# A change to a kernel

A Trainium2 kernel in Tile. Each change is traced through the code before it is run; then its result is given, and at the end why.

## The inputs

From the reference program:

~~~python
D_MODEL = 1024
BATCH = 1
SEQ = 2048
DEPTH = 1
D_MIX = D_MODEL
RWKV_WIDTH = D_MIX // 2
RWKV_HEAD_DIM = 64
RWKV_HEADS = RWKV_WIDTH // RWKV_HEAD_DIM
DECAY_LORA = 64
ICLR_LORA = 64
GATE_LORA = 128
GLA_V_WIDTH = D_MIX - RWKV_WIDTH
GLA_HEADS = 4
GLA_DV = GLA_V_WIDTH // GLA_HEADS
GLA_DK = GLA_DV // 2
GLA_K_WIDTH = GLA_HEADS * GLA_DK
GLA_GATE_LORA = 16
GLA_TAU = 16.0
GLA_CHUNK = 16
N_GROUPS = 4
EXPERTS_PER_GROUP = 8
N_EXPERTS = N_GROUPS * EXPERTS_PER_GROUP
TOP_K = 2
D_EXPERT = 512
MOE_BLOCK = 128
RMS_EPS = 1e-6
RWKV_GN_EPS = 64e-5
RWKV_SPLITS = (RWKV_WIDTH, RWKV_WIDTH, RWKV_WIDTH, DECAY_LORA, DECAY_LORA, ICLR_LORA, ICLR_LORA, GATE_LORA)
GLA_SPLITS = (GLA_K_WIDTH, GLA_K_WIDTH, GLA_V_WIDTH, GLA_GATE_LORA, GLA_GATE_LORA, GLA_V_WIDTH)
RWKV_COLS = sum(RWKV_SPLITS)
D_IN_PROJ = RWKV_COLS + sum(GLA_SPLITS)
kernel_name = 'bidir_hybrid_rwkv7_gla_hmoe'
~~~

The reference program's inputs, by name, type and shape:

~~~text
x: float32 [1, 2048, 1024]
ln1_w: float32 [1, 1024]
w_in: float32 [1, 1024, 3488]
rw_mu: float32 [1, 1920]
rw_w0_f: float32 [1, 512]
rw_w2_f: float32 [1, 64, 512]
rw_w0_b: float32 [1, 512]
rw_w2_b: float32 [1, 64, 512]
rw_a0_f: float32 [1, 512]
rw_a2_f: float32 [1, 64, 512]
rw_a0_b: float32 [1, 512]
rw_a2_b: float32 [1, 64, 512]
rw_g2: float32 [1, 128, 512]
rw_k_k: float32 [1, 512]
rw_k_a: float32 [1, 512]
rw_r_k: float32 [1, 8, 64]
rw_ln_w: float32 [1, 512]
rw_ln_b: float32 [1, 512]
gla_gw2_f: float32 [1, 16, 256]
gla_gb_f: float32 [1, 256]
gla_gw2_b: float32 [1, 16, 256]
gla_gb_b: float32 [1, 256]
gla_norm_w: float32 [1, 512]
w_out: float32 [1, 1024, 1024]
ln2_w: float32 [1, 1024]
moe_w_coarse: float32 [1, 1024, 4]
moe_b_coarse: float32 [1, 4]
moe_w_fine: float32 [1, 1024, 32]
moe_b_fine: float32 [1, 32]
moe_w_gate: float32 [1, 32, 1024, 512]
moe_w_up: float32 [1, 32, 1024, 512]
moe_w_down: float32 [1, 32, 512, 1024]
ln_f_w: float32 [1024]
~~~

## The kernel

This version passes the check below. Parts that the changes do not touch are left out, as marked.

~~~python
# ... lines 1 to 5 stand in the diff
from concourse._compat import with_exitstack
from concourse.masks import make_identity
F32 = mybir.dt.float32
F16 = mybir.dt.float16
F32R = mybir.dt.float32r
I32 = mybir.dt.int32
AF = mybir.ActivationFunctionType
ALU = mybir.AluOpType
AX = mybir.AxisListType
PSUM = bass.MemoryType.PSUM
DRAM = bass.MemoryType.DRAM
T = 2048
D = 1024
NT = T // 128
CH = 64
NCH = T // CH
NP = 4
# ... lines 23 to 26 left out
VECS = [("rw_mu", 15), ("rw_w0_f", 4), ("rw_w0_b", 4), ("rw_a0_f", 4),
        ("rw_a0_b", 4), ("rw_k_k", 4), ("rw_k_a", 4), ("rw_r_k", 4), ("rw_ln_w", 4),
        ("rw_ln_b", 4), ("gla_gb_f", 2), ("gla_gb_b", 2), ("gla_norm_w", 4), ("ln2_w", 8)]
NV = sum(n for _, n in VECS)
VOFF = {}
_o = 0
for _n, _c in VECS:
    VOFF[_n] = _o
    _o += _c
@with_exitstack
def tile_kernel(ctx, tc, I, out, dbg=None, stop=99):
    nc = tc.nc
# ... lines 39 to 45 stand in the diff
    sVT = dram.tile([NT, 128, 512], F32, name="sVT")
    sY = dram.tile([NT, 128, NP, 128], F32, name="sY")
    sW = dram.tile([NP, 2, 2, 64, 1024], F32, name="sW")
    sQ = dram.tile([NP, 2, 2, 64, 1024], F32, name="sQ")
    sLT = dram.tile([8, 128, 4, 256], F16, name="sLT")
    sGQ = dram.tile([NT, 128, 4, 256], F32, name="sGQ")
    sGV = dram.tile([NT, 128, 512], F32, name="sGV")
    sGL = dram.tile([64, T], F32, name="sGL")
    sGM = dram.tile([128, 4, NT, 2], F32, name="sGM")
    sOG = dram.tile([NT, 128, 4, 128], F32, name="sOG")
    sGO = dram.tile([NT, 128, 512], F32, name="sGO")
    sX2 = dram.tile([NT, 128, D], F32, name="sX2")
    sH = dram.tile([T, 2 * D], F16, name="sH")
    sT = dram.tile([2048 + 128, 32], I32, name="sT")
    sYb = dram.tile([2 * T, D], F32, name="sYb")
# ... lines 61 to 67 left out
    fdec = const.tile([128, 2, NP, NCH + 1], F32, name="fdec")
    vec = const.tile([128, NV], F32, name="vec")
    oms = const.tile([128, 15], F32, name="oms")
    kks = const.tile([128, NP], F32, name="kks")
    hm = const.tile([128, 15], F32, name="hm")
    hw0 = const.tile([128, 2, NP], F32, name="hw0")
    ha0 = const.tile([128, 2, NP], F32, name="ha0")
    hka = const.tile([128, NP], F32, name="hka")
    oka = const.tile([128, NP], F32, name="oka")
# ... lines 77 to 83 left out
        V.tensor_scalar(v, ss, scale, eps, op0=ALU.mult, op1=ALU.add)
        S.activation(y, v, AF.Sqrt)
        V.reciprocal(y, y)
        V.scalar_tensor_tensor(u, y, v, y, op0=ALU.mult, op1=ALU.mult)
        V.tensor_scalar(u, u, -0.5, 1.5, op0=ALU.mult, op1=ALU.add)
        V.tensor_tensor(y, y, u, op=ALU.mult)
        return y
    pool = lambda name, bufs=1, **kw: tc.tile_pool(name=name, bufs=bufs, reuse_waits="tile", **kw)
    p4, pxs = ExitStack(), ExitStack()
# ... lines 93 to 97 left out
    def split(wh, wl, src):
        S.activation(wh, src, AF.Copy, scale=SW)
        V.scalar_tensor_tensor(wl, src, SW, wh, op0=ALU.mult, op1=ALU.subtract)
    def weights(c0, wh, wl, n=128):
        for q in range(2):
            wr = wp.tile([128, 512], F32, name="wr", bufs=3).rearrange("p (k c) -> p k c", c=128)
            nc.sync.dma_start(wr[:, :, :n], I["w_in"][0, q * 512:(q + 1) * 512, c0:c0 + n].rearrange("(k p) c -> p k c", p=128))
            split(wh[:, 4 * q:4 * q + 4, 0:n], wl[:, 4 * q:4 * q + 4, 0:n], wr[:, :, :n])
    wsh = wp.tile([128, 4, 8, 128], F16, name="wsh", bufs=1)
    wsl = wp.tile([128, 4, 8, 128], F16, name="wsl", bufs=1)
    place = iter(range(1 << 20))
    def halves(c0):
        i = next(place) % 4
        weights(c0, wsh[:, i], wsl[:, i])
        return wsh[:, i], wsl[:, i]
    def block(wt, j):
        ps = pp.tile([128, 512], F32, name="ip")
        o = slice(j * 512, (j + 1) * 512)
# ... lines 116 to 121 left out
    def pull(gen, n=1):
        for _ in range(n):
            if next(gen, 0) == 0:
                return True
    pr = ExitStack()
# ... lines 127 to 130 left out
    def stream(cts, fin):
        wts = [halves(ct * 128) for ct in cts]
        old = None
        for j in range(5):
            pf, qt = [], []
            for i in range(3):
                if j < 4:
                    p = lo.tile([128, 514], F32, name=f"pf{i}", bufs=2)
                    q = pch.tile([128, 512], F32, name=f"ch{i}")
                    ps = yield from block(wts[i], j)
                    S.activation(p[:, 1:513], ps, AF.Copy, scale=IS2)
                    S.activation(q, ps, AF.Identity, scale=oms[:, cts[i]:cts[i] + 1])
                    if j == 0:
                        G.memset(p[:, 0:1], 0.0)
                    else:
                        G.tensor_copy(p[:, 0:1], old[0][i][:, 512:513])
                    pf.append(p)
                    qt.append(q)
                if j > 0:
                    po, qo = old[0][i], old[1][i]
                    if j < 4:
                        G.tensor_copy(po[:, 513:514], pf[i][:, 1:2])
                    else:
                        G.memset(po[:, 513:514], 0.0)
                    s = sb.tile([128, 512], F32, name="s")
                    G.tensor_tensor(s, po[:, 0:512], po[:, 2:514], op=ALU.add)
# ... lines 157 to 166 left out
    for d, sg in ((0, 1), (1, -1)):
        for hf in range(2):
            rr = slice(64 * hf, 64 * hf + 64)
            for q, base in ((0, -1), (1, 0)):
                G.affine_select(out=mG[d][rr, 64 * q:64 * q + 64], in_=rmask[rr, 0:64], pattern=[[sg, 64]],
                                compare_op=ALU.is_ge, fill=0.0, base=base, channel_multiplier=-sg)
    rm0 = rmask.rearrange("p (c t) -> p c t", t=CH)[:, :, 0:1]
# ... lines 174 to 177 left out
    def low(j, tiles):
        for i, z in enumerate(tiles[0:2]):
# ... lines 180 to 182 left out
            S.activation(hl[:, 0], z, AF.Copy, scale=LSC)
# ... lines 184 to 189 left out
        S.activation(z, z, AF.Tanh, scale=0.5)
        V.tensor_scalar(z, z, 0.5, 0.5, op0=ALU.mult, op1=ALU.add)
        for pi in range(NP):
# ... lines 193 to 195 left out
            S.activation(gs, ps, AF.Copy)
            nc.sync.dma_start(sBG[j * 4:(j + 1) * 4, :, 0, pi, :].rearrange("c p t -> p c t"),
                              gs.rearrange("p (c t) -> p c t", t=128))
    with pool("p0", 2) as p0:
# ... lines 200 to 202 left out
        def x_load(t):
            xts[t] = p0.tile([128, D], F32, name="xt", bufs=NX)
# ... lines 205 to 207 left out
        l1b = p0.tile([128, D], F32, name="l1b", bufs=1)
# ... lines 209 to 211 left out
        for t in range(NT):
# ... lines 213 to 215 left out
            sq = p0.tile([128, D], F32, name="sq", bufs=1)
# ... lines 217 to 220 left out
            o = slice(t * 128, (t + 1) * 128)
            for hf in range(2):
                pt = pm.tile([128, 512], F32, name=f"gr{hf}")
                for k in range(4):
                    c = (hf * 4 + k) * 128
                    P.transpose(pt[:, k * 128:(k + 1) * 128], xt[:, c:c + 128], idf)
                split(xh[:, hf * 4:hf * 4 + 4, o], xl[:, hf * 4:hf * 4 + 4, o], pt.rearrange("p (k t) -> p k t", t=128))
            if t == TV + 1:
                nc.scalar.dma_start(g2, I["rw_g2"][0])
            if t == TL:
                for i, nme in enumerate(("rw_w2_f", "rw_w2_b", "rw_a2_f", "rw_a2_b")):
# ... lines 232 to 234 left out
                    S.activation(lwh[:, i], t_, AF.Copy, scale=SW)
                    V.scalar_tensor_tensor(lwl[:, i], t_[0:64], SW, lwh[0:64, i], op0=ALU.mult, op1=ALU.subtract)
            if t == TV:
                rows = p0.tile([NV, 128], F32, name="vrows", bufs=1)
# ... lines 239 to 246 left out
                V.tensor_scalar(kks, VS("rw_k_k", NP), 256.0, None, op0=ALU.mult)
# ... lines 248 to 256 left out
        for _ in L0:
            pass
    psa = ExitStack()
    sa = psa.enter_context(pool("sa", 2))
    def scan_ops(d, pi, bi, r, k, kk, lt):
        o = slice((bi % 2) * 256, (bi % 2) * 256 + 256)
        cs = slice(pi * 128, (pi + 1) * 128)
        c4 = slice(4 * bi, 4 * bi + 4)
# ... lines 265 to 272 left out
        V.tensor_scalar(L, L, 0.5, 0.5, op0=ALU.mult, op1=ALU.add)
        V.tensor_tensor_scan(L, rmask, L, 0.0, op0=ALU.mult, op1=ALU.add)
        EP = sb.tile([128, 4, CH + 1], F32, name="EP")
        EM = sb.tile([128, 4, CH + 1], F32, name="EM")
        sp = lambda z: z.rearrange("p (c t) -> p c t", t=CH)
        for E, sc in ((EP, -KAP), (EM, KAP)):
            G.memset(E[:, :, 0:1], 1.0)
            S.activation(E[:, :, 1:CH + 1], sp(L), AF.Exp, scale=sc)
        V.tensor_copy(fdec[:, d, pi, bi * 4 + 1:bi * 4 + 5], EP[:, :, CH])
        kd = sb.tile([128, 256], F32, name="kd", bufs=4)
        V.tensor_scalar(kd, ta, hka[:, pi:pi + 1], oka[:, pi:pi + 1], op0=ALU.mult, op1=ALU.add)
        G.tensor_tensor(kd, kd, k[:, o], op=ALU.mult)
        O = sb.tile([128, 4, 4, CH], F32, name="O")
        lo_, hi_ = slice(0, CH), slice(1, CH + 1)
        if d == 0:
            ib, ik, ea, er, eb = 0, 1, EP[:, :, lo_], EP[:, :, hi_], EM[:, :, hi_]
        else:
            ib, ik, ea, er, eb = 1, 0, EM[:, :, hi_], EM[:, :, lo_], EP[:, :, lo_]
        V.scalar_tensor_tensor(O[:, :, ib, :], sp(ta), 1.0, sp(kk[:, o]), op0=ALU.add, op1=ALU.mult)
        V.tensor_tensor(O[:, :, ib, :], O[:, :, ib, :], eb, op=ALU.mult)
# ... lines 293 to 299 stand in the diff
        gt = sa.tile([128, 4, 2, 128], F32, name="gt")
        for hh in range(2):
            rr = slice(64 * hh, 64 * hh + 64)
            pg_ = pm.tile([128, 4, 128], F32, name=f"gr{hh}")
            for c in range(4):
                P.matmul(pg_[:, c, :], O[rr, c, 0:2, :], O[rr, c, 2:4, :], start=True, stop=True)
            V.tensor_tensor(gt[:, :, hh, :], pg_, mG[d][:, None, :].to_broadcast([128, 4, 128]), op=ALU.mult)
        h2 = slice(2 * pi, 2 * pi + 2)
        nc.sync.dma_start(sG[d][c4, :, h2, :].rearrange("c p h t -> p c (h t)"), gt.rearrange("p c h t -> p c (h t)"))
        for bk in range(2):
            r0 = 64 * d + 32 * bk
            nc.sync.dma_start(sW[pi, d, bk, bi * 8:bi * 8 + 8, :].rearrange("b (i j) -> i b j", j=32),
# ... lines 312 to 317 left out
        G.tensor_tensor(bks, O[:, :, 0:2, :].rearrange("p c a t -> p c (a t)"),
                        fdec[:, d, pi, f0:f0 + 4].unsqueeze(2).to_broadcast([128, 4, 128]), op=ALU.mult)
        return bks
    def tokmajor(d, pi, bi, bks):
        c4 = slice(4 * bi, 4 * bi + 4)
# ... lines 323 to 325 left out
        bt = sa.tile([128, 4, 128], F32, name="bt")
        S.activation(bt, pt, AF.Copy)
        nc.sync.dma_start(sBT[d][c4, :, pi, :].rearrange("c p x -> p c x"), bt)
    def inverse(d, pi, go):
        wb = sa.tile([128, 32, 32], F32, name="wb", bufs=1)
        nc.sync.dma_start(wb, sW[pi, d].rearrange("k b (i j) -> (k b) i j", j=32))
        yield
        qb = sa.tile([128, 32, 32], F32, name="qb", bufs=1)
        G.memset(qb, 0.0)
        G.memset(qb.rearrange("p a b -> p (a b)")[:, 0:1024:33], 1.0)
        tb = sa.tile([128, 16 * 16], F32, name="tb", bufs=1)
        if d == 0:
            steps = [(u, slice(0, u), slice(u, 32)) for u in range(31, 0, -1)]
        else:
            steps = [(u, slice(u + 1, 32), slice(0, u + 1)) for u in range(31)]
        for u, ra, ca in steps:
            m, n = ra.stop - ra.start, ca.stop - ca.start
            t_ = tb[:, 0:m * n].rearrange("p (a b) -> p a b", b=n)
            V.tensor_tensor(t_, wb[:, ra, u:u + 1].to_broadcast([128, m, n]), qb[:, u:u + 1, ca].to_broadcast([128, m, n]), op=ALU.mult)
# ... lines 345 to 347 left out
        S.activation(wb.rearrange("p j i -> p i j"), qb, AF.Copy)
# ... lines 349 to 351 left out
        dst = sG[d][:, 64 * d:64 * d + 64, 2 * pi:2 * pi + 2, 0:64]
        for bk in range(2):
            for hh in range(2):
                nc.sync.dma_start(dst[:, 32 * bk:32 * bk + 32, hh, 32 * bk:32 * bk + 32],
                                  qb[64 * bk + hh:64 * bk + 64:2])
        qq = []
        for i in range(2):
            z = sa.tile([128, 16, 32], F32, name=f"q{i}", bufs=1)
            for q in range(4):
                nc.sync.dma_start(z[32 * q:32 * q + 32], sQ[pi, d, i, 16 * q:16 * q + 16].rearrange("b (i j) -> i b j", j=32))
            qq.append(z)
# ... lines 363 to 365 left out
        for i in range(2):
            yield
            ps = pm.tile([128, 16, 32], F32, name="ms")
            for b in range(16):
                for q in range(4):
                    rr = slice(32 * q, 32 * q + 32)
                    P.matmul(ps[rr, b, :], src[0][rr, b, :], src[1][rr, b, :], start=True, stop=True)
            z = sa.tile([128, 16, 32], F32, name="zo", bufs=1)
            S.activation(z, ps, AF.Copy)
            src = (z, qq[1])
        for q in range(4):
            for hh in range(2):
                nc.sync.dma_start(
                    dst[8 * q:8 * q + 8, 32 * d:32 * d + 32, hh, 32 - 32 * d:64 - 32 * d].rearrange("c i j -> i c j"),
                    src[0][32 * q:32 * q + 32].rearrange("i (c h) j -> i c h j", h=2)[:, :, hh, :])
    G.memset(fdec[:, :, :, 0:1], 1.0)
    ready = {}
    def operands(pi):
        def fin(j, tiles):
# ... lines 385 to 399 left out
            S.activation(vt, ps, AF.Copy)
            nc.scalar.dma_start(sVT[j * 4:j * 4 + 4, :, pi * 128:(pi + 1) * 128].rearrange("t p c -> p t c"),
# ... lines 402 to 404 left out
    def gate(h):
        wt = halves(1920 + 1056 + h * 128)
        for j in range(4):
            ps = yield from block(wt, j)
# ... lines 409 to 415 left out
    def decay_low():
        wc = wsh[:, next(place) % 4]
        weights(1920 + 1024, wc[:, :, 0:32], wc[:, :, 32:64], 32)
        for j in range(4):
            ps = pp.tile([128, 512], F32, name="ip")
            o = slice(j * 512, (j + 1) * 512)
            for k in range(8):
                P.matmul(ps[0:64], wc[:, k, 0:64], xh[:, k, o], start=(k == 0), stop=False, skip_group_check=True)
            yield
            for k in range(8):
                P.matmul(ps[0:32], wc[:, k, 0:32], xl[:, k, o], start=False, stop=(k == 7), skip_group_check=True)
# ... lines 427 to 430 left out
    def streams():
        for pi in range(NP):
            yield from operands(pi)
        yield from decay_low()
        for h in range(4):
            yield from gate(h)
# ... lines 437 to 442 left out
    units = [(pi, bi, d) for pi in range(NP) for bi in range(8) for d in range(2)]
    st = {}
    def first(pi, bi, d):
        if d == 0:
            st["lt"] = sb.tile([128, 4, 256], F16, name="lt")
            nc.scalar.dma_start(st["lt"], sLT[bi])
            st["kd"] = []
        k, r, v, kk = ready[pi, bi // 2]
        O, kd = scan_ops(d, pi, bi, r, k, kk, st["lt"])
        st["kd"].append(kd)
        return O
    def bonus(pi, bi, kds):
        k, r, v, kk = ready[pi, bi // 2]
        o = slice((bi % 2) * 256, (bi % 2) * 256 + 256)
        kf, kb = kds
        G.tensor_tensor(kf, kf, kb, op=ALU.add)
# ... lines 459 to 464 left out
    O = first(*units[0])
    for u, (pi, bi, d) in enumerate(units):
        if bi == 0 and d == 0:
            gos.append([sa.tile([128, 16, 32], F32, name=f"go{z}") for z in range(2)])
        kds = st["kd"]
        if u + 1 < len(units):
            On = first(*units[u + 1])
        pull(A)
        bks = gram(d, pi, bi, O, gos[pi][d])
# ... lines 474 to 480 left out
        O = On
# ... lines 482 to 487 left out
    pge = ExitStack()
# ... lines 489 to 500 left out
    def decays(j, pd):
        c4 = slice(4 * j, 4 * j + 4)
        gl = ge.tile([64, 512], F32, name="gl")
        nc.sync.dma_start(gl, sGL[:, j * 512:(j + 1) * 512])
        A_ = ge.tile([128, 4, 512], F32, name="A", bufs=2)
        B_ = ge.tile([128, 4, 512], F32, name="B", bufs=2)
        dec[j] = A_, B_
        gmx = ge.tile([128, 4, 4, 2], F32, name="gmx", bufs=2)
# ... lines 509 to 515 left out
        S.activation(A_, A_, AF.Exp, scale=-1.0)
        yield
        S.activation(A_, A_, AF.Ln, bias=1.0)
        yield
        for i, (tl, d) in enumerate(un):
# ... lines 521 to 527 left out
            else:
                V.tensor_scalar(gmx[:, i, :, 1], a3[:, :, 127], -1.0, None, op0=ALU.mult)
                G.tensor_tensor(b, b, a, op=ALU.subtract)
                src = b3
            V.tensor_copy(gmx[:, i, :, 0], src[:, :, 63])
            V.tensor_tensor(b3, src, gmx[:, i, :, 0:1].to_broadcast([128, 4, 128]), op=ALU.subtract)
            for hh in range(2):
                nc.sync.dma_start(sGM[64 * d:64 * d + 64, 2 * tl + hh, c4], gmx[64 * hh:64 * hh + 64, i])
# ... lines 536 to 541 left out
    for _ in A:
        pull(nxt)
    for _ in nxt:
        pass
    pr.close()
    CAP = 160
    HTB = 1
    NSLOT = 2048 + 128
    wcol = const.tile([128, NT, 2], F32, name="wcol")
    ovl = const.tile([1, 3, 64], I32, name="ovl")
    bcast = lambda a, n: bass.AP(tensor=a.tensor, offset=a.offset, ap=[[0, 128], [1, n]])
    cq = ctx.enter_context(pool("cq", 3))
    p3 = ExitStack()
    c1 = p3.enter_context(pool("c1"))
    cy = p3.enter_context(pool("cy", 2))
    cl = p3.enter_context(pool("cl", 2))
    cw = p3.enter_context(pool("cw", 2))
# ... lines 559 to 590 stand in the diff
                cur["l"] = cy.tile([128, 2, NP, 128], F32, name="yl")
                for d in range(2):
# ... lines 593 to 658 stand in the diff
                nc.sync.dma_start(sY[chunk(d, s) // 2], yt[:, d])
    def post(s, yt):
        bg = cx.tile([128, 2, 2, NP * 128], F32, name="bg")
        for d in range(2):
            nc.scalar.dma_start(bg[:, d], sBG[chunk(d, s) // 2].rearrange("p a q t -> p a (q t)"))
        y2 = yt.rearrange("p d q t -> p d (q t)")
        sq = cx.tile([128, 2, 512], F32, name="sq")
        for d in range(2):
            pm = ps2.tile([128, 512], F32, name="ms")
            P.matmul(pm, bones, y2[:, d], start=True, stop=True)
            yield
            V.scalar_tensor_tensor(y2[:, d], pm, -1.0 / 64, y2[:, d], op0=ALU.mult, op1=ALU.add)
            S.activation(sq[:, d], y2[:, d], AF.Square)
            pv = ps2.tile([128, 512], F32, name="ms")
# ... lines 673 to 677 left out
        S.activation(sq, sq, AF.Exp, scale=-0.5)
        yield
        V.tensor_tensor(y2, y2, sq, op=ALU.mult)
        for pi in range(NP):
            V.tensor_scalar(yt[:, :, pi, :], yt[:, :, pi, :], VC("rw_ln_w", pi), VC("rw_ln_b", pi), op0=ALU.mult, op1=ALU.add)
        yield
        for d in range(2):
            G.tensor_tensor(y2[:, d], y2[:, d], bg[:, d, 1], op=ALU.add)
            V.tensor_tensor(y2[:, d], y2[:, d], bg[:, d, 0], op=ALU.mult)
            todo.append((chunk(d, s) // 2, yt[:, d]))
            yield
    pgb, pgl = ExitStack(), ExitStack()
    f, b = slice(0, 64), slice(64, 128)
    gla = {}
    def gla_in():
# ... lines 693 to 695 left out
        def v_part(t):
            o = slice(t * 128, (t + 1) * 128)
# ... lines 698 to 703 left out
            vs = wp.tile([128, 512], F32, name="wr", bufs=3)
            S.activation(vs, ps, AF.Copy, scale=IS2)
# ... lines 706 to 710 left out
        for t in range(VH):
            yield from v_part(t)
            yield
        wts = [halves(1920 + 256 * ai + 128 * tl) for tl, ai in cols]
        def products(j):
            c4 = slice(4 * j, 4 * j + 4)
            for n, (tl, ai) in enumerate(cols):
                ps = yield from block(wts[n], j)
                for d in range(2):
                    qs = wp.tile([128, 512], F32, name="wr", bufs=3)
                    V.scalar_tensor_tensor(qs, ps, IS2 * (1.0 if ai else 0.125), dec[j][ai][:, 2 * tl + d], op0=ALU.mult, op1=ALU.mult)
                    for hh in range(2):
                        nc.sync.dma_start(
                            sGQ[c4, 64 * d:64 * d + 64, 2 * tl + hh, ai * 128:ai * 128 + 128].rearrange("c p t -> p c t"),
                            qs[64 * hh:64 * hh + 64, :].rearrange("p (c t) -> p c t", t=128))
# ... lines 726 to 728 left out
        for j in range(4):
            nxt = decays(j + 1, ps2) if j < 3 else iter(())
            for _ in products(j):
                pull(nxt)
                yield
            for _ in nxt:
                yield
        pge.close()
        z = next(place) % 4
        assert z == 0
        gb = pgb.enter_context(pool("gb"))
        pgu = ExitStack()
# ... lines 741 to 747 left out
        lo_, hi_ = slice(0, NT - 1), slice(1, NT)
        V.memset(gf, 0.0)
        V.tensor_tensor(gf[f, lo_], gmid[f, hi_], gmid[f, lo_], op=ALU.subtract)
        V.tensor_tensor(gf[f, lo_], gf[f, lo_], gend[f, lo_], op=ALU.add)
        V.tensor_tensor(gf[b, hi_], gmid[b, lo_], gmid[b, hi_], op=ALU.subtract)
        V.tensor_tensor(gf[b, hi_], gf[b, hi_], gend[b, lo_], op=ALU.subtract)
        S.activation(gf, gf, AF.Exp, scale=1.0 / 16)
        V.memset(St[f, 0], 0.0)
        V.memset(St[b, NT - 1], 0.0)
        def keys(t):
# ... lines 758 to 760 left out
            pk = ps2.tile([128, 4, 128], F32, name="ms")
# ... lines 762 to 766 left out
        def forward(t):
            V.tensor_tensor(St[f, t + 1], St[f, t + 1], St[f, t], op=ALU.add)
            V.tensor_tensor(St[f, t + 1], St[f, t + 1], gf[f, t].unsqueeze(2).to_broadcast([64, 4, 128]), op=ALU.mult)
        def parts(t, kr, vs):
            pu = ps2.tile([128, 4, 128], F32, name="ms")
            for h in range(4):
                P.matmul(pu[:, h, :], kr[:, h, :], vs[:, h * 128:(h + 1) * 128], start=True, stop=True)
            if t < NT - 1:
                V.tensor_copy(St[f, t + 1], pu[f])
            if t > 0:
                S.activation(St[b, t - 1], pu[b], AF.Copy)
        done, t = 0, VH
        for z in SEQ:
            if z:
                kr = yield from keys(t)
                vs = yield from v_part(t)
# ... lines 783 to 796 left out
    def gla_out():
# ... lines 798 to 801 left out
        mF = gw.tile([128, 128], F32, name="mF", bufs=1)
        mB = gw.tile([128, 128], F32, name="mB", bufs=1)
        G.affine_select(out=mF, in_=ones, pattern=[[1, 128]], compare_op=ALU.is_ge, fill=0.0, base=0, channel_multiplier=-1)
        G.affine_select(out=mB, in_=ones, pattern=[[-1, 128]], compare_op=ALU.is_ge, fill=0.0, base=0, channel_multiplier=1)
        St, gf = gla["St"], gla["gf"]
        gl2 = {}
        def load(c):
            qk = gw.tile([128, 4, 256], F32, name="qk", bufs=3)
            nc.sync.dma_start(qk, sGQ[c])
            vt = gw.tile([128, 4, 128], F32, name="vf", bufs=3)
            nc.scalar.dma_start(vt, sGV[c].rearrange("p (h v) -> p h v", v=128))
            gl2[c] = qk, vt
        def scores(c):
            if c < NT - 1:
                V.tensor_tensor(St[b, c], St[b, c], St[b, c + 1], op=ALU.add)
                V.tensor_tensor(St[b, c], St[b, c], gf[b, c + 1].unsqueeze(2).to_broadcast([64, 4, 128]), op=ALU.mult)
# ... lines 818 to 826 left out
            ab = gw.tile([128, 4, 128], F32, name="w1", bufs=1)
            V.tensor_tensor(at, pf, mF[:, None, :].to_broadcast([128, 4, 128]), op=ALU.mult)
            V.tensor_tensor(ab, pb, mB[:, None, :].to_broadcast([128, 4, 128]), op=ALU.mult)
            V.tensor_tensor(at, at, ab, op=ALU.add)
            gl2[c] = qk, vt, at
        def mixed(c):
# ... lines 833 to 835 left out
            po = ps2.tile([128, 4, 128], F32, name="ms")
# ... lines 837 to 842 left out
            S.activation(gl2["o"][:, c % 2], po2, AF.Copy)
            gl2[c] = gl2["o"], sq
        def normed(c):
            o2, sq = gl2.pop(c)
            if c % 2 == 1:
                gl2["r"] = gw.tile([128, 2, 512], F32, name="r2", bufs=1)
            r2 = gl2["r"]
            pv = ps2.tile([128, 512], F32, name="ms")
# ... lines 851 to 876 left out
    F, W = [gla_in()], []
    for s in range(NCH // 2 + 2):
        for _ in chain(s):
            for _ in range(FP["gla" in cur]):
                pull_all(F)
            pull_all(W)
            if F or "gla" in cur:
                continue
            cur["gla"] = 1
# ... lines 886 to 890 left out
            G.memset(emp, 4 * T)
            nc.sync.dma_start(sT.rearrange("(p a) e -> p a e", p=128), emp[:, None, :].to_broadcast([128, NSLOT // 128, 32]))
            def out_weights():
                for k in range(8):
                    wr = q1.tile([128, D], F32, name="wor", bufs=2)
# ... lines 896 to 909 left out
            G.iota(io32, pattern=[[1, 32]], base=0, channel_multiplier=0, allow_small_or_imprecise_dtypes=True)
            idt = q1.tile([128, NT, 2], I32, name="idt")
            G.iota(idt, pattern=[[128, NT], [T, 2]], base=0, channel_multiplier=1)
# ... lines 913 to 915 left out
            G.affine_select(out=trih, in_=oneh, pattern=[[1, 128]], compare_op=ALU.is_ge, fill=0.0, base=-1, channel_multiplier=-1)
            V.memset(cnt, 0.0)
            F.append(gla_out())
            W.append(out_weights())
    while F or W:
        pull_all(F)
        pull_all(W)
    pgl.close()
    pgb.close()
    cx = p3.enter_context(pool("cx"))
    qs = p4.enter_context(pool("qs", 2, space=PSUM, side="right"))
    q2 = p4.enter_context(pool("q2", 2, side="right"))
    qr = p4.enter_context(pool("qr", 2, side="right"))
# ... lines 929 to 935 stand in the diff
        nc.sync.dma_start(dbg["sMX"], sGO.rearrange("c p (h t) -> c p h t", h=4))
        p3.close()
        pp2.close()
        return
    def first_max(src, mx, io, n, w, g):
        eq = qr.tile([128, GR4, 8], F32, name="eq")[:, 0:g, 0:n]
        V.tensor_tensor(eq, src, mx.unsqueeze(2).to_broadcast([128, g, n]), op=ALU.is_lt)
        V.scalar_tensor_tensor(eq, eq, 64.0, io[:, None, 0:n].to_broadcast([128, g, n]), op0=ALU.mult, op1=ALU.add)
        ix = qr.tile([128, GR4], F32, name=f"ix{w}")[:, 0:g]
        V.tensor_reduce(ix, eq, axis=AX.X, op=ALU.min)
        oh = qr.tile([128, GR4, 8], F32, name=f"oh{w}")[:, 0:g, 0:n]
        V.tensor_tensor(oh, io[:, None, 0:n].to_broadcast([128, g, n]), ix.unsqueeze(2).to_broadcast([128, g, n]), op=ALU.is_equal)
        return oh, ix
    def route(t0, lg, g):
        bc = lambda z, n: z.unsqueeze(2).to_broadcast([128, g, n])
        c, f = lg[:, :, 0:4], lg[:, :, 4:36]
        cm = qr.tile([128, GR4], F32, name="cm")[:, 0:g]
        V.tensor_reduce(cm, c, axis=AX.X, op=ALU.max)
        ec = qr.tile([128, GR4, 4], F32, name="ec")[:, 0:g]
        V.tensor_tensor(ec, c, bc(cm, 4), op=ALU.subtract)
        S.activation(ec, ec, AF.Exp)
        pg = qr.tile([128, GR4], F32, name="pg")[:, 0:g]
        V.tensor_reduce(pg, ec, axis=AX.X, op=ALU.add)
# ... lines 959 to 961 left out
        for j in range(g):
            V.tensor_tensor(fs4[:, j], f[:, j].rearrange("p (g e) -> p e g", e=8),
                            og[:, j][:, None, :].to_broadcast([128, 8, 4]), op=ALU.mult)
        fs = qr.tile([128, GR4, 8], F32, name="fs")[:, 0:g]
        V.tensor_reduce(fs, fs4, axis=AX.X, op=ALU.add)
        m1 = qr.tile([128, GR4], F32, name="m1")[:, 0:g]
        m2 = qr.tile([128, GR4], F32, name="m2")[:, 0:g]
        V.tensor_reduce(m1, fs, axis=AX.X, op=ALU.max)
        o1, i1 = first_max(fs, m1, io32, 8, 1, g)
        V.scalar_tensor_tensor(fs, o1, -3.0e38, fs, op0=ALU.mult, op1=ALU.add)
        V.tensor_reduce(m2, fs, axis=AX.X, op=ALU.max)
        o2, i2 = first_max(fs, m2, io32, 8, 2, g)
        yield
        V.tensor_tensor(m2, m2, m1, op=ALU.subtract)
        S.activation(m2, m2, AF.Exp)
        V.scalar_tensor_tensor(pg, m2, 1.0, pg, op0=ALU.add, op1=ALU.mult)
# ... lines 978 to 980 left out
        for ix in (i1, i2):
            V.scalar_tensor_tensor(ix, gi, 8.0, ix, op0=ALU.mult, op1=ALU.add)
            o = qr.tile([128, GR4, 32], F16, name=f"OH{len(oh)}")[:, 0:g]
            V.tensor_tensor(o, io32[:, None, :].to_broadcast([128, g, 32]), bc(ix, 32), op=ALU.is_equal)
            oh.append(o)
        ob = qr.tile([128, GR4, 32], F16, name="ob")[:, 0:g]
        V.tensor_tensor(ob, oh[0], oh[1], op=ALU.add)
# ... lines 988 to 996 left out
        for k, ix in enumerate((i1, i2)):
            tp = qr.tile([128, GR4, 32], F32, name="tp")[:, 0:g]
            V.tensor_tensor(tp, ps_, oh[k], op=ALU.mult)
            px = qr.tile([128, GR4], F32, name="px")[:, 0:g]
            V.tensor_reduce(px, tp, axis=AX.X, op=ALU.add)
            V.scalar_tensor_tensor(px, px, 32.0, ix, op0=ALU.mult, op1=ALU.add)
            pi_ = qr.tile([128, GR4], I32, name=f"pi{k}")[:, 0:g]
            V.tensor_copy(pi_, px)
            places.append(pi_)
        yield
        for k, pi_ in enumerate(places):
            for j in range(g):
                ins = G.indirect_dma_start(out=sTf, out_offset=bass.IndirectOffsetOnAxis(ap=pi_[:, j:j + 1], axis=0),
                                           in_=idt[:, order[t0 + j], k:k + 1], in_offset=None)
                for o in scat:
# ... lines 1012 to 1021 stand in the diff
        order.append(t)
        gx = q2.tile([128, 4, 128], F32, name="gx", bufs=3)
        nc.sync.dma_start(gx, sGO[t].rearrange("p (h t) -> p h t", t=128))
        xt = q2.tile([128, D], F32, name="xo", bufs=3)
        nc.scalar.dma_start(xt, I["x"][0, t * 128:(t + 1) * 128, :])
        mh = q2.tile([128, 8, 128], F16, name="mh", bufs=3)
        ml = q2.tile([128, 8, 128], F16, name="ml", bufs=3)
        for z, o in ((gx, slice(4, 8)), (yr, slice(0, 4))):
            S.activation(mh[:, o], z, AF.Copy, scale=LSC)
            V.scalar_tensor_tensor(ml[:, o], z, LSC, mh[:, o], op0=ALU.mult, op1=ALU.subtract)
        ks = list(range(4, 8)) + list(range(4))
        for n in range(2):
# ... lines 1034 to 1039 left out
        cur["st"].append(nc.sync.dma_start(sX2[t], xt).ins)
        hT = q2.tile([128, 8, 128], F32, name="hT", bufs=HTB)
        for hf in range(2):
            pt = ps2.tile([128, 4, 128], F32, name="ms")
            for k in range(4):
                P.transpose(pt[:, k, :], xt[:, (hf * 4 + k) * 128:(hf * 4 + k + 1) * 128], idf)
            S.activation(hT[:, hf * 4:hf * 4 + 4, :], pt, AF.Copy)
        h2 = q2.tile([128, D], F32, name="h2")
        ss = q2.tile([128, 1], F32, name="ss")
        S.activation(h2, xt, AF.Square, accum_out=ss)
# ... lines 1050 to 1054 left out
        gi = next(i for i, z in enumerate(ends) if pos < z)
        t0 = ends[gi] - GRP[gi]
        if pos == t0:
            cur["lg"] = qr.tile([128, GR4, 36], F32, name="lg")
        V.scalar_tensor_tensor(cur["lg"][:, pos - t0, :], pl_, rs, brt, op0=ALU.mult, op1=ALU.add)
        if pos == ends[gi] - 1:
            routes.append(route(t0, cur["lg"][:, 0:GRP[gi]], GRP[gi]))
        V.scalar_tensor_tensor(h2, xt, rs, l2b, op0=ALU.mult, op1=ALU.mult)
        hh = q2.tile([128, 2, D], F16, name="hh")
        S.activation(hh[:, 0], h2, AF.Copy, scale=SW)
        V.scalar_tensor_tensor(hh[:, 1], h2, SW, hh[:, 0], op0=ALU.mult, op1=ALU.subtract)
        nc.sync.dma_start(sH[t * 128:(t + 1) * 128, :], hh.rearrange("p a d -> p (a d)"))
    def tiles():
        while len(order) < NT:
            if todo:
                yield from outproj(*todo.pop(0))
            yield
    cur["st"] = []
    todo, posts, routes, B = [], [post(NCH // 2 + 1, cur["y"])], [], tiles()
    for s in range(NCH // 2 + 2, NCH):
        cur["s"] = s
        for _ in chain(s):
# ... lines 1077 to 1079 left out
        if s % 2:
            posts.append(post(s, cur["y"]))
    cur["s"], cur["st"] = NCH, []
# ... lines 1083 to 1085 left out
    p5, p6 = ExitStack(), ExitStack()
    m1_ = p5.enter_context(pool("m1"))
    mp = {"wq": p6.enter_context(pool("wq", 4)), "wsp": [p6.enter_context(pool("wsp", 6))] * 6}
    wpl = iter(range(1 << 20))
    def weights_of(e, res, dyn=False):
        for i, (nme, kt) in enumerate((("moe_w_gate", 4), ("moe_w_up", 4), ("moe_w_down", 2))):
            src = I[nme][0, e] if not dyn else I[nme][0, bass.ds(e, 1)].rearrange("o k f -> (o k) f")
            for c in range(2):
# ... lines 1094 to 1096 left out
                whl = mp["wsp"][next(wpl) % len(mp["wsp"])].tile([128, 2, 2048], F16, name="whl")
                wh, wl = whl[:, 0], whl[:, 1]
                for q in range(2):
                    o = slice(1024 * q, 1024 * q + 1024)
                    split(wh[:, o], wl[:, o], wr[:, o])
                    yield
                res.append(tuple(z.rearrange("p (k f) -> p k f", k=kt) for z in (wh, wl)))
    wts = []
    W = weights_of(0, wts)
    while not pull(B):
        pull_all(routes)
        if len(order) >= WT and cur["st"]:
            with tc.issue_after(cur["st"].pop()):
# ... lines 1110 to 1112 left out
    for _ in W:
# ... lines 1114 to 1122 left out
    if True:
# ... lines 1124 to 1140 left out
        for n in range(4):
            G.memset(qtr[32 * n:32 * n + 32, :], n)
        idq = m1_.tile([128, 32], I32, name="idq")
        V.tensor_scalar(idq, idr, 4, None, op0=ALU.mult)
        V.tensor_tensor(idq, idq, qtr.to_broadcast([128, 32]), op=ALU.add)
# ... lines 1146 to 1148 left out
        def scatter(dst, ix, src, bound):
            ins = G.indirect_dma_start(out=dst, out_offset=bass.IndirectOffsetOnAxis(ap=ix, axis=0), in_=src, in_offset=None,
# ... lines 1151 to 1162 left out
        def expert(wts, xs, sc, sc2=None):
# ... lines 1164 to 1166 left out
            for a in range(2):
                for kq in range(2):
# ... lines 1169 to 1175 left out
                    ins = S.activation(o, pt[:, :, 0:nt], AF.Copy) if a == 0 else V.tensor_copy(o, pt[:, :, 0:nt])
# ... lines 1177 to 1193 left out
                last["V"] = V.tensor_tensor(al[:, m, 0:nt], sg[:, 0:nt], ah[:, m, 0:nt], op=ALU.subtract).ins
                yield
            ym = cq.tile([128, 2, NP, 128], F32, name="yt").rearrange("p d q t -> p (d q t)")
# ... lines 1197 to 1207 left out
                    last["V"] = V.tensor_scalar(ym[:, 512:1024], pd, dn, None, op0=ALU.mult).ins
# ... lines 1209 to 1247 left out
        last = {}
        PL = (0, 1, 2, 2, 2, 2, 1, 1, 2)
        xs = gather(tkm[:, 0:1], tkr[:, 0:1])
        for e in range(32):
            nxt, W = [], iter(())
            xe = xs
            if e < 31:
                xs, W = gather(tkm[:, e + 1:e + 2], tkr[:, e + 1:e + 2]), weights_of(e + 1, nxt)
# ... lines 1256 to 1267 left out
        for t in range(0, NT, 2):
            xr.append(fx.tile([128, 2, D], F32, name=f"xr{t}"))
            load = nc.sync.dma_start(xr[-1], sX2[t:t + 2].rearrange("t p d -> p t d"))
        with ExitStack() as p7:
# ... lines 1272 to 1275 left out
            with tc.For_i(0, nbr, 1) as iv:
                er = nc.values_load(ovl[0:1, 0, bass.ds(iv, 1)], min_val=0, max_val=31)
                br = nc.values_load(ovl[0:1, 1, bass.ds(iv, 1)], min_val=0, max_val=NSLOT - 128)
# ... lines 1279 to 1288 left out
        def summed(t):
            yt = f2.tile([128, 2, D], F32, name="yf", bufs=6)
# ... lines 1291 to 1314 left out
def kernel(**inputs):
# ... lines 1316 to 1327 left out
    for i, (shape, dtype) in enumerate(_OUTS):
        dt = _mybir.dt.from_np(_np.dtype(dtype))
        outs.append(nc.dram_tensor(f"out_{i}_dram", shape, dt, kind="ExternalOutput").ap())
# ... lines 1331 to 1334 left out
~~~

## The check

Each version is built for the chip and then run in the instruction-level simulator with its race detector on. The run must end, and the outputs must be finite and agree with the reference within bounds. A version can fail by a data race, a semaphore race, a deadlock, NaN or inf, wrong values, a read of memory that it has not written, or a refusal by the build. The simulator fills memory that was never written with NaN and refuses most reads of bytes that still belong to an earlier tile. Tile gives a tile its slot at its first write; tiles of one tag take their slots in the order in which the code first writes them, while other ready work may be reordered; a deadlock over slots is found when the kernel is built.

## Change 1, to the kernel above

~~~diff
--- before.py
+++ after.py
@@ -1,5 +1,5 @@
 import math
-from contextlib import ExitStack
+from contextlib import ExitStack, nullcontext
 import concourse.bass as bass
 import concourse.tile as tile
 from concourse import mybir
@@ -39,7 +39,7 @@
     V, S, G, P = nc.vector, nc.scalar, nc.gpsimd, nc.tensor
     dram = ctx.enter_context(tc.tile_pool(name="dram", bufs=1, space=DRAM))
     const = ctx.enter_context(tc.tile_pool(name="const", bufs=1))
-    sAR = [dram.tile([NCH, 128, NP, 2 * CH], F32, name=f"sAR{d}") for d in range(2)]
+    sAR = [dram.tile([NCH, 64, 8, 2 * CH], F32, name=f"sAR{d}") for d in range(2)]
     sG = [dram.tile([NCH, 128, 8, 2 * CH], F32, name=f"sG{d}") for d in range(2)]
     sBT = [dram.tile([NCH, 128, NP, 128], F32, name=f"sBT{d}") for d in range(2)]
     sBG = dram.tile([NT, 128, 2, NP, 128], F32, name="sBG")
@@ -293,7 +293,9 @@
         V.scalar_tensor_tensor(O[:, :, 2, :], sp(kk[:, o]), -0.5, ea, op0=ALU.mult, op1=ALU.mult)
         G.tensor_tensor(O[:, :, ik, :], sp(kd), eb, op=ALU.mult)
         V.tensor_tensor(O[:, :, 3, :], sp(r[:, o]), er, op=ALU.mult)
-        nc.sync.dma_start(sAR[d][c4, :, pi, :].rearrange("c p x -> p c x"), O[:, :, 2:4, :].rearrange("p c a t -> p c (a t)"))
+        for hh in range(2):
+            nc.sync.dma_start(sAR[d][c4, :, 2 * pi + hh, :].rearrange("c p x -> p c x"),
+                              O[64 * hh:64 * hh + 64, :, 2:4, :].rearrange("p c a t -> p c (a t)"))
         return O, kd
     def gram(d, pi, bi, O, go):
         c4 = slice(4 * bi, 4 * bi + 4)
@@ -559,32 +561,44 @@
     pp2 = ExitStack()
     ps2 = pp2.enter_context(pool("ps2", 2, space=PSUM))
     chunk = lambda d, s: s if d == 0 else NCH - 1 - s
-    N = [[c1.tile([128, 2, 2, 2, 64], F32, name=f"N{hf}{i}") for i in range(2)] for hf in range(2)]
-    for hf in range(2):
-        for i in range(2):
-            G.memset(N[hf][i], 0.0)
+    fd = c1.tile([128, 8, NCH + 1], F32, name="fd")
+    for d in range(2):
+        for hh in range(2):
+            nc.sync.dma_start(fd[64 * d:64 * d + 64, hh::2, :], fdec[64 * hh:64 * hh + 64, d])
     fcol = lambda d, s: s + 1 if d == 0 else NCH - 1 - s
+    BR = [slice(64 * d, 64 * d + 64) for d in range(2)]
+    OR = BR[::-1]
     cur = {}
+    def vload(s):
+        res = []
+        for d in range(2):
+            c = chunk(d, s)
+            z = cl.tile([128, 8, 64], F32, name=f"uv{d}")
+            (nc.sync if d else nc.scalar).dma_start(
+                z[OR[d]], sVT[c // 2, 64 * (c % 2):64 * (c % 2) + 64, :].rearrange("t (h v) -> t h v", v=64))
+            res.append(z)
+        return res
+    cur["uv"] = vload(0)
+    for d in range(2):
+        G.memset(cur["uv"][d][BR[d]], 0.0)
     def chain(s):
         last, second = s == NCH - 1, s >= NCH // 2
-        ar, gr, bt, uv = [], [], [], []
+        ar, bt, uv = [], [], cur["uv"]
+        tb = cl.tile([128, 8, 128], F32, name="tb")
         for d in range(2):
             c = chunk(d, s)
             eng = nc.sync if d else nc.scalar
-            z = cl.tile([128, NP, 128], F32, name=f"ar{d}")
-            eng.dma_start(z, sAR[d][c])
+            z = cl.tile([128, 8, 128], F32, name=f"ar{d}")
+            eng.dma_start(z[BR[d]], sAR[d][c])
+            eng.dma_start(z[OR[d]], sG[d][c, OR[d]])
             ar.append(z)
-            z = cl.tile([128, 8, 128], F32, name=f"gr{d}")
-            eng.dma_start(z, sG[d][c])
-            gr.append(z)
+            eng.dma_start(tb[BR[d]], sG[d][c, BR[d]])
             if not last:
                 z = cl.tile([128, 8, 64], F32, name=f"bt{d}")
                 eng.dma_start(z, sBT[d][c].rearrange("p q (h k) -> p (q h) k", h=2))
                 bt.append(z)
-            z = cl.tile([128, 8, 64], F32, name=f"uv{d}")
-            G.memset(z[64 * d:64 * d + 64], 0.0)
-            eng.dma_start(z[64 - 64 * d:128 - 64 * d], sVT[c // 2, 64 * (c % 2):64 * (c % 2) + 64, :].rearrange("t (h v) -> t h v", v=64))
-            uv.append(z)
+        if not last:
+            cur["uv"] = vload(s + 1)
         if s % 2 == 0:
             cur["y"] = cq.tile([128, 2, NP, 128], F32, name="yt")
             if second:
@@ -593,66 +607,61 @@
                     nc.scalar.dma_start(cur["l"][:, d], sY[chunk(d, s) // 2])
         yt = cur["y"]
         col = lambda d: slice(64 * (chunk(d, s) % 2), 64 * (chunk(d, s) % 2) + 64)
-        bank = lambda: [ps2.tile([128, 4, 64], F32, name="xu", bufs=4) for _ in range(2)]
+        bank = lambda n="xu": [ps2.tile([128, 4, 64], F32, name=n) for _ in range(2)]
         HD = [(hf, d) for hf in range(2) for d in range(2)]
         px = bank()
         for i in range(4):
-            for st in range(2):
-                for hf, d in HD:
-                    h, o = 4 * hf + i, px[hf][64 * d:64 * d + 64, i, :]
-                    if st == 0:
-                        P.matmul(o, ar[d][:, h // 2, 0:64], N[hf][s % 2][:, d, i // 2, i % 2, :], start=True, stop=False)
-                    else:
-                        P.matmul(o, gr[d][:, h, 0:64], uv[d][:, h, :], start=False, stop=True)
+            for hf, d in HD:
+                h = 4 * hf + i
+                P.matmul(px[hf][BR[d], i, :], ar[d][:, h, 0:64], uv[d][:, h, :], start=True, stop=True)
         xs = cw.tile([128, 8, 64], F32, name="xs")
         S.activation(xs[:, 0:4], px[0], AF.Copy)
         V.tensor_copy(xs[:, 4:8], px[1])
+        py = bank("yo")
+        first = {}
+        def yhalf(st):
+            for q in range(NP):
+                for d in range(2):
+                    for hh in range(2):
+                        h, o = 2 * q + hh, py[d][64 * hh:64 * hh + 64, q, :]
+                        if st == 0:
+                            with tc.issue_after(first[d, hh]) if (d, hh) in first else nullcontext():
+                                m = P.matmul(o, uv[d][:, h, :], ar[d][:, h, 64:128], start=(d, hh) not in first, stop=False,
+                                             skip_group_check=True)
+                            first.setdefault((d, hh), m.ins)
+                        else:
+                            P.matmul(o, uv[d][BR[d], h, :], tb[BR[d], h, 64:128], start=False, stop=True, skip_group_check=True)
+        yhalf(0)
+        if not last:
+            for d in range(2):
+                G.tensor_tensor(cur["uv"][d][BR[d]], uv[d][BR[d]], fd[BR[d], :, fcol(d, s)].unsqueeze(2).to_broadcast([64, 8, 64]), op=ALU.mult)
         yield
         pu = bank()
         for i in range(4):
             for hf, d in HD:
-                br, h = slice(64 * d, 64 * d + 64), 4 * hf + i
-                P.matmul(pu[hf][br, i, :], gr[d][br, h, 0:64], xs[br, h, :], start=True, stop=True)
+                h = 4 * hf + i
+                P.matmul(pu[hf][BR[d], i, :], tb[BR[d], h, 0:64], xs[BR[d], h, :], start=True, stop=True)
         for hf in range(2):
-            S.activation(uv[0][0:64, 4 * hf:4 * hf + 4, :], pu[hf][0:64], AF.Copy)
-            V.tensor_copy(uv[1][64:128, 4 * hf:4 * hf + 4, :], pu[hf][64:128])
-        if not last:
-            tn = cw.tile([128, 2, 2, 2, 64], F32, name="tn")
-            for hf, d in HD:
-                for hh in range(2):
-                    rr = slice(64 * hh, 64 * hh + 64)
-                    G.tensor_tensor(tn[rr, hf, d], N[hf][s % 2][rr, d, :, hh, :],
-                                    fdec[rr, d, 2 * hf:2 * hf + 2, fcol(d, s)].unsqueeze(2).to_broadcast([64, 2, 64]), op=ALU.mult)
+            S.activation(uv[0][BR[0], 4 * hf:4 * hf + 4, :], pu[hf][BR[0]], AF.Copy)
+            V.tensor_copy(uv[1][BR[1], 4 * hf:4 * hf + 4, :], pu[hf][BR[1]])
         yield
         if not last:
             pn = bank()
             for i in range(4):
                 for hf, d in HD:
-                    h, rr = 4 * hf + i, slice(64 * (i % 2), 64 * (i % 2) + 64)
-                    P.matmul(pn[hf][rr, 2 * d + i // 2, :], bt[d][:, h, :], uv[d][:, h, :], start=True, stop=True)
-            for hf in range(2):
-                for hh in range(2):
-                    rr = slice(64 * hh, 64 * hh + 64)
-                    V.tensor_tensor(N[hf][(s + 1) % 2][rr, :, :, hh, :], tn[rr, hf],
-                                    pn[hf][rr].rearrange("p (d q) v -> p d q v", d=2), op=ALU.add)
-            yield
-        py = bank()
+                    h = 4 * hf + i
+                    P.matmul(pn[hf][BR[d], i, :], bt[d][:, h, :], uv[d][:, h, :], start=True, stop=True)
+            for hf, d in HD:
+                o = cur["uv"][d][BR[d], 4 * hf:4 * hf + 4, :]
+                V.tensor_tensor(o, o, pn[hf][BR[d]], op=ALU.add)
+            yield
+        yhalf(1)
         for d in range(2):
-            for h2 in range(2):
-                for st in range(2):
-                    for hf in range(2):
-                        for hh in range(2):
-                            h, o = 4 * hf + 2 * h2 + hh, py[hf][64 * hh:64 * hh + 64, 2 * d + h2, :]
-                            if st == 0:
-                                P.matmul(o, N[hf][s % 2][:, d, h2, hh, :], ar[d][:, h // 2, 64:128], start=True, stop=False)
-                            else:
-                                P.matmul(o, uv[d][:, h, :], gr[d][:, h, 64:128], start=False, stop=True)
-        for hf, d in HD:
-            o, z = yt[:, d, 2 * hf:2 * hf + 2, col(d)], py[hf][:, 2 * d:2 * d + 2]
+            o = yt[:, d, :, col(d)]
             if second:
-                V.tensor_tensor(o, z, cur["l"][:, d, 2 * hf:2 * hf + 2, col(d)], op=ALU.add)
+                V.tensor_tensor(o, py[d], cur["l"][:, d, :, col(d)], op=ALU.add)
             else:
-                S.activation(o, z, AF.Copy)
+                S.activation(o, py[d], AF.Copy)
         yield
         if s % 2 == 1 and not second:
             for d in range(2):
@@ -929,7 +938,7 @@
     sTf = sT.rearrange("s (e o) -> (s e) o", o=1)
     scat = []
     WT = 10
-    GRP = (4, 4, 4, 3, 1)
+    GRP = (4, 4, 4, 2, 2)
     GR4 = max(GRP)
     ends = [sum(GRP[:i + 1]) for i in range(len(GRP))]
     if stop <= 2:
@@ -1012,10 +1021,11 @@
                     tc.declare_no_dep(ins.ins, o.ins, reason="places of different tokens")
                 scat.append(ins)
                 yield
+    spl = iter(range(1 << 20))
     def small(n):
         if cur["s"] < NCH:
             return ps2.tile([128, 512], F32, name="ms")[:, 0:n]
-        return ps2.tile([128, 4, 64], F32, name="xu", bufs=4).rearrange("p a b -> p (a b)")[:, 0:n]
+        return ps2.tile([128, 4, 64], F32, name=("xu", "yo")[next(spl) % 2]).rearrange("p a b -> p (a b)")[:, 0:n]
     order = []
     def outproj(t, yr):
         pos = len(order)
~~~

### Trace

1. Hunks in order.
- Import: `nullcontext` is added.
- `sAR`: DRAM shape goes from `[NCH,128,NP,128]` to `[NCH,64,8,128]`.
- `scan_ops`: one store of `O[:, :, 2:4]` becomes two, one per `hh`.
- Setup: the `N` tiles and their memsets go; `fd` [128,8,33], `BR`, `OR`, `vload` and a memset of the `uv` BR halves arrive.
- `chain` loads: `ar{d}` becomes 8 heads wide, half from `sAR` and half from `sG`; `gr{d}` goes; `tb` arrives.
- `chain` compute: state moves into `uv[BR]`; `tn` goes; the PSUM tag `xu` drops from 4 to 2 buffers and a tag `yo` appears.
- `GRP`: (4,4,4,3,1) becomes (4,4,4,2,2).
- `small`: alternates `xu` and `yo`.

2. Does the `sAR` layout agree at both ends? `O` holds head 2·pi+hh on partitions 64·hh to 64·hh+63. The store puts `O[64 * hh:64 * hh + 64, :, 2:4, :]` into `sAR[d][c4, :, 2 * pi + hh, :]`, both [64,4,128] after the rearranges. pi 0..3 and hh 0..1 cover heads 0..7. The load `z[BR[d]] <- sAR[d][c]` is [64,8,128] to [64,8,128]. The layouts agree.

3. `fd`: `fd[64d:64d+64, hh::2, :]` is [64,4,33], and `fdec[64hh:64hh+64, d]` is [64,NP,33] with NP = 4 and NCH+1 = 33. All of `fdec` is produced earlier (`fdec[:, :, :, 0:1]` by memset, the rest by `V.tensor_copy`), and Tile orders the DMA behind those writers. The old `tn` read `fdec[rr, d, pi, fcol]`; the new read is `fd[BR[d], h, fcol]` with h = 2·pi+hh, the same number.

4. Is the first product the same? The old px was ar·N plus gr·uv, where uv was zero on 64d..64d+63 and V on the other half. So only `sG` rows OR contributed in the second term. The new single matmul contracts `[sAR on BR; sG on OR]` against `[state on BR; V on OR]`: the same sum in one K=128 matmul with `start=True, stop=True`. Its [64,64] outputs go to `px[hf][BR[d], i]`, and i, hf, d fill both tiles before `xs` is copied.

5. The state's life, s = 0: `vload(0)` writes OR by DMA and the memset writes BR, so `uv` is whole. `chain(0)` takes `uv = cur["uv"]` and then sets `cur["uv"] = vload(1)`. GpSimd writes `cur["uv"][BR] = uv[BR]*fd`, SBUF only, with all operands on the same partitions. Only afterwards in code do `S.activation(uv[0][BR[0]]...)` and its Vector partner overwrite the old state with u, so Tile's write-after-read ordering covers both the GpSimd reader and `yhalf(0)`. Then `pn = bt·uv` with [u; V], and `V.tensor_tensor(o, o, pn[hf][BR[d]])` adds it, with one PSUM input. That is old N·fdec + pn.
Middle, s = 16: same, with `second` true. Last, s = 31: no vload, no scaling, no pn; `uv` remains the list taken at entry. No byte is read unwritten.

6. Slots of `uv{d}`, 2 buffers: in chain(s), uv(s+1) needs the slot of uv(s-1), whose final reader is `yhalf(1)` in chain(s-1). `for _ in chain(s)` exhausts one generator before the next starts, so the release precedes the request in code and no cycle follows. `tb`, 2 buffers, is written whole by two half DMAs (BR[0], BR[1]) each trip.

7. Second product: pu uses `tb[BR[d], h, 0:64]`, which is `sG[d][c, BR[d]]`, exactly the old `gr[d][br, h, 0:64]`. The two d's share a bank but write quadrants 0-1 and 2-3. The Trainium skill reports a collision of TensorE row tiles for one bank × quadrant; these quadrants differ.

8. The y sum: old N·ar + [u;V]·gr. `yhalf(0)` gives state·ar on BR plus V·gr on OR; `yhalf(1)` adds u·`tb[BR, h, 64:128]`. The terms match, and head h = 2q+hh lands at partitions 64hh, column q, as `yt[:, d, :, col(d)]` expects.

9. Can a start clear a neighbour's partial sum? The Trainium skill's PSUM page says `first_mm` clears the whole bank on the quadrants written. In `py[d]`, q = 0 for hh = 0 carries `start=True` on quadrants 0-1, and hh = 1 on quadrants 2-3. For q = 1..3, `start` is False, bits are clear, and the matmul overwrites. Could q = 1 be scheduled before q = 0? `tc.issue_after(first[d, hh])` puts an edge on the same engine, and matmuls complete in program order. `yhalf(1)` touches the same addresses as `yhalf(0)`, so it follows. Only `py[d]` occupies that bank, since PSUM tiles are padded to a bank. `skip_group_check=True` stands on both halves.

10. Row tiles in `yhalf(1)`: bank `py[0]` takes only rows 0-63 and `py[1]` only rows 64-127, so no two row tiles of that half meet in a bank. `uv[BR]` and `tb[BR]` start on the same partition. Evacuation happens after the loop, both banks by one engine.

11. Space. PSUM ps2 tags seen: xu 4 + ms 2 = 6 banks before; xu 2 + yo 2 + ms 2 = 6 now. SBUF `cl`: ar+gr were 2·2·(2048+4096) = 24576 B; ar+tb are 2·2·4096 + 2·4096 = 24576 B. `N` (4096 B) becomes `fd` (1056 B), and `tn` disappears. Nothing grows.

12. PSUM slots inside a chain: px, pu and pn each take both `xu` buffers, and each is evacuated before the next is first written. `yo` spans one chain and is drained at its end. No hold crosses a later request.

13. `small` after the chain: xu, yo, xu, yo draws in turn on two tags of two buffers each, four buffers in all as before, each 256 columns. Its callers (lines 988-996 and 1050-1054) are partly left out, so how long each tile is held cannot be fully read; a hold over two requests of one tag would be needed to block.

14. `GRP` sums to 16, `ends` = 4,8,12,14,16, and GR4 stays 4, so `lg` and the route tiles keep their sizes. The last group starts at pos 14. Names: chain's `first = {}` is local and hides the outer function only there, which chain does not call.

15. Weighing: no step ended in a fault. The riskiest access is the shared accumulation bank of `py[d]` with a single start per (d, hh), closed by `tc.issue_after(first[d, hh])`. The remaining doubt is the unseen callers of `small` and any unseen use of `N` or the old `sAR` shape. The forecast is that the version passes.

Verdict before the run: it passes the check (chance of passing: 86 in 100).

### Result

The version passed the check.

## Why change 1 passed

A near version failed with a data race:

~~~text
PsumBankConflict: PSUM bank conflict (core 0): PE WRITE(yo_9940) and the earlier PE WRITE(yo_9940) both use PSUM bank 2, partitions 0-31, and nothing orders them: the earlier instruction is PE instruction #6992 and engine PE is only synchronized with PE instructions through #6957. PSUM collision: two Tensor Engine matmuls from different row tiles (stationary operands at SBUF partitions 0 and 64, tiling mode 64x64) write the same PSUM bank quadrant (partitions 0-63 and 0-63) without ordering. The PE array runs different row tiles of one tiling mode concurrently; on trn2 this is NRT error 1004 (PSUM_COLLISION) at 4 or more fp32 columns per matmul and silently wrong sums at 1-2 columns.
[cut]
~~~

From that version to this one:

~~~diff
--- before.py
+++ after.py
@@ -621,16 +621,15 @@
         first = {}
         def yhalf(st):
-            for d in range(2):
-                for h2 in range(2):
-                    for hf in range(2):
-                        for hh in range(2):
-                            h, o = 4 * hf + 2 * h2 + hh, py[hf][64 * hh:64 * hh + 64, 2 * d + h2, :]
-                            if st == 0:
-                                with tc.issue_after(first[hf, hh]) if (hf, hh) in first else nullcontext():
-                                    m = P.matmul(o, uv[d][:, h, :], ar[d][:, h, 64:128], start=(hf, hh) not in first, stop=False,
-                                                 skip_group_check=True)
-                                first.setdefault((hf, hh), m.ins)
-                            else:
-                                P.matmul(o, uv[d][BR[d], h, :], tb[BR[d], h, 64:128], start=False, stop=True, skip_group_check=True)
+            for q in range(NP):
+                for d in range(2):
+                    for hh in range(2):
+                        h, o = 2 * q + hh, py[d][64 * hh:64 * hh + 64, q, :]
+                        if st == 0:
+                            with tc.issue_after(first[d, hh]) if (d, hh) in first else nullcontext():
+                                m = P.matmul(o, uv[d][:, h, :], ar[d][:, h, 64:128], start=(d, hh) not in first, stop=False,
+                                             skip_group_check=True)
+                            first.setdefault((d, hh), m.ins)
+                        else:
+                            P.matmul(o, uv[d][BR[d], h, :], tb[BR[d], h, 64:128], start=False, stop=True, skip_group_check=True)
         yhalf(0)
         if not last:
@@ -658,10 +657,10 @@
             yield
         yhalf(1)
-        for hf, d in HD:
-            o, z = yt[:, d, 2 * hf:2 * hf + 2, col(d)], py[hf][:, 2 * d:2 * d + 2]
+        for d in range(2):
+            o = yt[:, d, :, col(d)]
             if second:
-                V.tensor_tensor(o, z, cur["l"][:, d, 2 * hf:2 * hf + 2, col(d)], op=ALU.add)
+                V.tensor_tensor(o, py[d], cur["l"][:, d, :, col(d)], op=ALU.add)
             else:
-                S.activation(o, z, AF.Copy)
+                S.activation(o, py[d], AF.Copy)
         yield
         if s % 2 == 1 and not second:
~~~

The risky place is the second half of the y product. It contracts only 64 rows, `uv[d][BR[d], h, :]`, so the stationary operand starts at SBUF partition 0 for d = 0 and 64 for d = 1: two row tiles.

The deciding rule, in the Trainium skill's PSUM page and in the message, is that different row tiles of one tiling mode must not write one bank × quadrant unordered. Program order on TensorE is not enough.

The near version wrote `py[hf][64 * hh:64 * hh + 64, 2 * d + h2, :]`. Each bank then took both values of d, on the same partitions whenever hh matched. The message reports exactly that: tag `yo`, operands at partitions 0 and 64, mode 64x64, both writing partitions 0-63.

The passing version writes `py[d][64 * hh:64 * hh + 64, q, :]`. Bank `py[0]` sees only rows 0-63 in this half and `py[1]` only rows 64-127. The evacuation follows with `py[d]`. The kernel before the change mixed d in a bank too, but there `uv[d][:, h, :]` used all 128 rows, so no row tiles existed.

The single start per (d, hh) is kept first by `tc.issue_after(first[d, hh])`, because `first_mm` clears the bits of the whole bank on the quadrants written.

The trace in hindsight. The forecast was right. Step 10 decided it: it found that in `yhalf(1)` each `py[d]` bank meets one row tile, which the near version's message confirms as the real risk. Step 9 closed the accumulation bits.

Step 11 is false in one number: "`N` (4096 B)". There are four tiles of 2·2·2·64 fp32, 2048 B each, so 8192 B; the conclusion that space shrinks stands.

Step 13 rested on left-out callers of `small`; the pass settles that no deadlock or slot fault follows, at the build or in the simulator. It also settles the weighing step's doubt about unseen uses of `N` or the old `sAR` shape. A chip run is not run.

To carry over. When a change narrows a matmul's contraction to part of the partitions, list for each PSUM bank and quadrant the SBUF start partitions of the stationary operands that write it, and check that row tiles of one tiling mode starting at different partitions do not share one without a wait or an explicit drain.
